# A change to a kernel

A Trainium2 kernel in Tile for eight cores. Each change is traced through the code before it is run; then its result is given, and at the end why.

## The inputs

From the reference program:

~~~python
D_MODEL = 1024
BATCH = 1
SEQ = 1024
DEPTH = 1
MEM_LEN = 256
HEAD_DIM = 64
Q_BLOCK = 128
EPS = 1e-6
SB_HEADS = 8
SB_WIDTH = SB_HEADS * HEAD_DIM
DIL_CONFIG = ((128, 1), (512, 4), (2048, 16))
N_DIL_GROUPS = 3
DIL_HEADS_PER_GROUP = 4
DIL_HEADS = N_DIL_GROUPS * DIL_HEADS_PER_GROUP
DIL_WIDTH = DIL_HEADS * HEAD_DIM
DIL_OUT_WIDTH = DIL_HEADS_PER_GROUP * HEAD_DIM
DIL_STREAM_KEYS = 128
ALIBI_MAX_BIAS = 8.0
MEM_HEADS = 4
MEM_HEAD_DIM = 128
MEM_WIDTH = MEM_HEADS * MEM_HEAD_DIM
N_BRANCHES = 3
IN_WIDTH = 3 * SB_WIDTH + 3 * DIL_WIDTH + MEM_WIDTH
IN_SPLITS = (SB_WIDTH, 2 * SB_WIDTH, 3 * SB_WIDTH,
             3 * SB_WIDTH + DIL_WIDTH, 3 * SB_WIDTH + 2 * DIL_WIDTH, 3 * SB_WIDTH + 3 * DIL_WIDTH)
PEER_HEADS = 8
PEER_KEYS = 128
PEER_EXPERTS = PEER_KEYS * PEER_KEYS
PEER_TOPK = 16
PEER_QDIM = 256
PEER_HALF = PEER_QDIM // 2
PEER_CHUNK = 128
kernel_name = 'hybrid_sb_dilated_mem_peer_block'
_drawn_inputs = setup_float32
def setup_float32(seed: int = 0) -> dict:
    key = jax.random.key(0)
    ks = jax.random.split(key, 24)
    D = D_MODEL
    def nrm(k, shape, scale):
        return jax.random.normal(k, shape, jnp.float32) * scale
    def gain(k, n):
        return 1.0 + 0.02 * jax.random.normal(k, (DEPTH, n), jnp.float32)
    return {
        'x': nrm(ks[0], (BATCH, SEQ, D), 1.0),
        'mem': nrm(ks[1], (BATCH, MEM_LEN, D), 1.0),
        'g_mix': gain(ks[2], D),
        'g_mem': gain(ks[3], D),
        'w_in': nrm(ks[4], (DEPTH, D, IN_WIDTH), D ** -0.5),
        'w_mem_kv': nrm(ks[5], (DEPTH, D, 2 * MEM_WIDTH), D ** -0.5),
        'g_q_dil': gain(ks[6], HEAD_DIM),
        'g_k_dil': gain(ks[7], HEAD_DIM),
        'g_q_mem': gain(ks[8], MEM_HEAD_DIM),
        'g_k_mem': gain(ks[9], MEM_HEAD_DIM),
        'w_o_sb': nrm(ks[10], (DEPTH, SB_WIDTH, D), SB_WIDTH ** -0.5),
        'w_o_dil': nrm(ks[11], (DEPTH, DIL_OUT_WIDTH, D), DIL_OUT_WIDTH ** -0.5),
        'w_o_mem': nrm(ks[12], (DEPTH, MEM_WIDTH, D), MEM_WIDTH ** -0.5),
        'w_gate': nrm(ks[13], (DEPTH, D, N_BRANCHES * D), D ** -0.5),
        'b_gate': nrm(ks[14], (DEPTH, N_BRANCHES * D), 0.02),
        'w_out': nrm(ks[15], (DEPTH, D, D), D ** -0.5),
        'g_ffn': gain(ks[16], D),
        'w_peer_q': nrm(ks[17], (DEPTH, D, PEER_HEADS * PEER_QDIM), D ** -0.5),
        'peer_subkeys': nrm(ks[18], (DEPTH, PEER_HEADS, 2, PEER_KEYS, PEER_HALF), PEER_HALF ** -0.5),
        'peer_u': nrm(ks[19], (DEPTH, PEER_EXPERTS, D), D ** -0.5),
        'peer_v': nrm(ks[20], (DEPTH, PEER_EXPERTS, D), (PEER_HEADS * PEER_TOPK) ** -0.5),
    }
def setup_float32(seed=0):
    import zlib
    import numpy as np
    out = dict(_drawn_inputs(seed))
    spreads = {}
    factors = {'g_mix': 5.316,
     'g_mem': 8.0,
     'g_q_dil': 8.0,
     'g_k_dil': 8.0,
     'g_q_mem': 8.0,
     'g_k_mem': 8.0,
     'b_gate': 8.0,
     'g_ffn': 42.388}
    for name, (base, spread) in spreads.items():
        noise = np.random.default_rng([zlib.crc32(name.encode()), seed]).standard_normal(out[name].shape)
        drawn = base * np.exp(spread * noise) if base else spread * noise
        out[name] = __import__('jax').numpy.asarray(drawn.astype(out[name].dtype))
    for name, factor in factors.items():
        out[name] = (out[name] * factor).astype(out[name].dtype)
    return out
def setup_inputs():
    return {k: jnp.asarray(v).astype(jnp.bfloat16) for k, v in setup_float32(0).items()}
~~~

## The kernel

This version passes the check below. Parts that the changes do not touch are left out, as marked.

~~~python
from collections import deque
import numpy as np
from concourse import mybir, bass
from concourse.kernels.custom_comms import mesh
F32 = mybir.dt.float32
F16 = mybir.dt.float16
BF = mybir.dt.bfloat16
F32R = mybir.dt.float32r
U32 = mybir.dt.uint32
AF = mybir.ActivationFunctionType
OP = mybir.AluOpType
AX = mybir.AxisListType
# ... lines 13 to 27 left out
    for par in range(2):
# ... lines 29 to 51 left out
def kernel(tc, ins, outs):
# ... lines 53 to 55 left out
    par = pid % 2
    opar = 1 - par
# ... lines 58 to 64 left out
    V, S, G, T, SY = nc.vector, nc.scalar, nc.gpsimd, nc.tensor, nc.sync
    x_in = ins["x"][0]
    w_in = ins["w_in"][0]
    persist = tc.tile_pool(name="persist", bufs=1)
    pp = persist.__enter__()
    psum = tc.tile_pool(name="ps", bufs=1, space=bass.MemoryType.PSUM)
    ps = psum.__enter__()
    def b1(dt=F32, shape=None):
        return ps.tile(shape or [128, 512], dt, tag="b1", name="b1", bufs=2)
    def f1(dt=F32, shape=None):
        return ps.tile(shape or [128, 512], dt, tag="f1", name="f1", bufs=2)
# ... lines 76 to 84 left out
    def after(a, b):
        tc.add_manual_dep(a.ins, b.ins.name, mybir.DependencyInfo(mybir.DependencyClass.NoSync, mybir.DependencyReason.DATA), reason="order")
# ... lines 87 to 92 left out
    proj_cm = tc.tile_pool(name="proj", bufs=1)
    jp = proj_cm.__enter__()
    gl0 = pp.tile([8, 128], BF, name="gl0")
    S.dma_start(out=gl0[:], in_=ins["g_mix"][0].rearrange("(k p) -> k p", p=128))
    c16 = pp.tile([128, 256], F16, name="c16")
    S.dma_start(out=c16[:], in_=c_d[:, :])
    xt = [jp.tile([128, 1024], BF, name=f"xt{i}", tag=f"xt{i}", bufs=1) for i in range(8)]
    xv = x_in.rearrange("(j b) d -> b j d", b=2)
    def ldx(i, eng):
        p_ = par if i < 4 else opar
        eng.dma_start(out=xt[i][:], in_=row(xv[bass.ds(p_, 1), (i % 4) * 128 : (i % 4) * 128 + 128, :]))
    for i in range(4):
        ldx(i, SY)
    wt = jp.tile([128, 8, 960], BF, name="wt")
    wv = jp.tile([128, 8, 192], BF, name="wv")
    def ldw(dst, col, n):
        SY.dma_start(out=dst, in_=w_in[:, bass.ds(col, n)].rearrange("(k p) c -> p k c", p=128))
# ... lines 110 to 120 left out
    sbm = ep.tile([128, 128], BF, name="sbm")
    slp = pp.tile([128, 4], F32, name="slp")
    for e in wcols:
        if e is None:
            for i in range(4, 8):
                ldx(i, SY)
            SY.dma_start(out=sbm[:], in_=row(sb_d[bass.ds(par, 1), :, :]))
# ... lines 128 to 130 left out
    xo = ep.tile([128, 1024], BF, name="xo")
    for b in range(2):
        SY.dma_start(
# ... lines 134 to 138 left out
    gl = pp.tile([32, 128], BF, name="gl")
    G.memset(gl[:], 0.0)
    SY.dma_start(out=gl[8:16, :], in_=ins["g_mem"][0].rearrange("(k p) -> k p", p=128))
    SY.dma_start(out=gl[16:24, :], in_=ins["g_ffn"][0].rearrange("(k p) -> k p", p=128))
    for h in range(2):
        SY.dma_start(out=gl[24:25, 64 * h : 64 * h + 64], in_=ins["g_q_dil"][0:1, :])
# ... lines 145 to 151 stand in the diff
    for i in range(2):
        SY.dma_start(
            out=wm[:, :, i * 128 : i * 128 + 128],
            in_=ins["w_mem_kv"][0][:, bass.ds(i * 512 + hd * 128, 128)].rearrange("(k p) c -> p k c", p=128),
        )
    gapt = ep.tile([128, 33 * 128], BF, name="gapt")
    SY.dma_start(out=gapt[:], in_=row(gaps_d[bass.ds(par, 1), :, :]))
    SY.dma_start(out=slp[:], in_=row(sl_d[bass.ds(hd, 1), :, :]))
    idh = c16[:, 0:128]
    iota = c16[:, 128:256]
    idb = pp.tile([128, 128], BF, name="idb")
    V.tensor_copy(idb[:], idh)
# ... lines 164 to 166 left out
    G.memset(ones[:], 1.0)
    blk = pp.tile([128, 128], F32, name="blk")
    G.memset(blk[:], 0.0)
    G.memset(blk[0:64, 0:64], 1.0)
    G.memset(blk[64:128, 64:128], 1.0)
    onesr = pp.tile([128, 256], F32R, name="onesr")
    G.tensor_copy(onesr[:, 0:128], ones[:])
    G.tensor_copy(onesr[:, 128:256], blk[:])
    ones_b = pp.tile([1, 128], BF, name="ones_b")
    G.memset(ones_b[:], 1.0)
    gf = pp.tile([128, 32], F32, name="gf")
    pg = b1(BF, [128, 8])
    T.transpose(pg[:], gl0[:], idb[0:8, 0:8])
    V.tensor_copy(gf[:, 0:8], pg[:])
    i16r = pp.tile([128, 16, 16], F16, name="i16r")
    G.tensor_copy(i16r[:], iota[:, 0:16].unsqueeze(2).to_broadcast([128, 16, 16]))
    mhalf = pp.tile([128, 1], F32, name="mhalf")
    G.memset(mhalf[:], -0.5)
    epst = pp.tile([128, 1], F32, name="epst")
    G.memset(epst[:], EPS)
    def rms(o, i):
        G.tensor_scalar(o, i, 1.0 / 1024, EPS, OP.mult, OP.add)
        G.tensor_tensor(o, o, mhalf[: o.shape[0], 0:1].to_broadcast(list(o.shape)), OP.pow)
# ... lines 190 to 196 left out
    QX = ep.tile([128, 2, 512], F32, name="QX")
    K2S = ep.tile([128, 512], F32, name="K2S")
    MQ = ep.tile([128, 512], F32, name="MQ")
    MK = ep.tile([128, 256], F32, name="MK")
    MV = ep.tile([128, 2, 128], F16, name="MV")
    QS = ep.tile([128, 8, 128], F32, name="QS")
    KS = ep.tile([128, 1024], F32, name="KS")
# ... lines 204 to 207 left out
    G.memset(sendB[64:128, :, 0:64], 0.0)
    G.memset(sendB[0:64, :, 0:64], 0.0)
    ssq = jp.tile([128, 16], F32, name="ssq")
    rst = jp.tile([128, 16], F32, name="rst")
    rbc = jp.tile([128, 1280], F32, name="rbc")
    hi = jp.tile([128, 8, 1024], F16, name="hi")
    lo = jp.tile([128, 8, 1024], F16, name="lo")
    def sumsq(i, t, eng):
        junk = jp.tile([128, 1024], F16, name="junk", tag="junk" + eng, bufs=1)
        if eng == "S":
# ... lines 218 to 225 stand in the diff
            V.tensor_scalar(dg[:], ident[:], rst[:, i0 + i : i0 + i + 1], None, OP.mult)
            T.matmul(pr[:, i * 128 : i * 128 + 128], lhsT=ones[:], rhs=dg[:], start=True, stop=True)
        V.tensor_copy(rbc[:, i0 * 128 : (i0 + n) * 128], pr[:, : n * 128])
    def feature_major(half):
        cs_ = slice(half * 512, half * 512 + 512)
        for k2 in range(4):
            pt = f1(BF, [128, 2, 512])
            for kk in range(2):
                k = k2 * 2 + kk
                for i in range(4):
                    T.transpose(pt[:, kk, i * 128 : i * 128 + 128], xt[half * 4 + i][:, k * 128 : k * 128 + 128], idb[:])
            for kk in range(2):
                k = k2 * 2 + kk
                S.activation(hi[:, k, cs_], pt[:, kk, :], AF.Copy, scale=gf[:, k : k + 1])
                V.scalar_tensor_tensor(lo[:, k, cs_], pt[:, kk, :], gf[:, k : k + 1], hi[:, k, cs_], OP.mult, OP.subtract)
    def project(a, m, half, two=True, ps_=b1):
        p_ = ps_()
        n = 0
        tot = 16 if two else 8
        for src in (hi, lo) if two else (hi,):
            for k in range(8):
                T.matmul(p_[:m, :], lhsT=wt[:, k, a : a + m], rhs=src[:, k, half * 512 : half * 512 + 512], start=(n == 0), stop=(n == tot - 1))
                n += 1
        return p_
    def scaled(dst, p_, half, m=128):
        V.tensor_tensor(dst, p_[:m, :], rbc[:m, half * 512 : half * 512 + 512], OP.mult)
    VKo = jp.tile([128, 512], F32, name="VKo")
    SVo = jp.tile([64, 512], F32, name="SVo")
    VST = jp.tile([64, 1024], F16, name="VST")
    feature_major(0)
    p0 = project(320, 128, 0)
    p1 = project(448, 128, 0)
    for i in range(4):
        sumsq(i, xt[i][:], "S")
    bcast(0, 4)
    scaled(QX[:, 0, :], p0, 0)
    scaled(K2S[:], p1, 0)
    feature_major(1)
    p2 = project(256, 64, 0, two=False)
    scaled(SVo[:], p2, 0, 64)
    p3 = project(832, 128, 1)
    for i in range(4, 8):
        sumsq(i, xt[i][:], "V" if i % 2 else "S")
# ... lines 269 to 296 stand in the diff
    F = deque()
    pend = []
    def flush():
        while pend:
            pend.pop(0)()
    def fill(k=1):
        for _ in range(k):
            if F:
                pe, ev = F.popleft()
                r = pe()
                flush()
                if ev:
                    pend.append(lambda ev=ev, r=r: ev(r))
            else:
# ... lines 311 to 320 stand in the diff
        st = {}
        def p1():
            st["p"] = f1()
            for k in range(8):
                T.matmul(st["p"][:, :], lhsT=wt[:, k, a : a + 128], rhs=hi[:, k, half * 512 : half * 512 + 512], start=(k == 0), stop=False)
# ... lines 326 to 328 left out
        F.append((p1, None))
        F.append((p2, lambda r: scaled(dst, st["p"], half)))
    def u_vd(i0):
        st = {}
        def pe():
            for i in (i0, i0 + 1):
                st[i] = f1()
                nn = 192 if i < 4 else 64
                for k in range(8):
# ... lines 338 to 343 stand in the diff
        for src in (mhi, mlo):
            for k in range(8):
                T.matmul(pk[:, 0:256], lhsT=wm[:, k, 0:128], rhs=src[:, k, :], start=(n == 0), stop=(n == 15))
                n += 1
        return pk
    def mv_pe():
        pv = f1()
        for i in range(2):
            for k in range(8):
                T.matmul(pv[:, i * 128 : i * 128 + 128], lhsT=mhi[:, k, i * 128 : i * 128 + 128], rhs=wm[:, k, 128:256], start=(k == 0), stop=(k == 7))
        return pv
    def mv_ev(pv):
        for i in range(2):
            S.activation(MV[:, i, :], pv[:, i * 128 : i * 128 + 128], AF.Copy, scale=rst[:, 8 + i : 9 + i])
    ho = jp.tile([128, 1024], F16, name="ho", tag="junkV", bufs=1)
    def hot_pe():
        pt = f1(F16, [128, 8, 128])
# ... lines 361 to 363 left out
    def hot_ev(pt):
        V.tensor_tensor(hoT[:], pt[:], gf[:, 0:8].unsqueeze(2).to_broadcast([128, 8, 128]), OP.mult)
    gws = {}
    bgs = {}
    def ldgw(cb):
        if cb < 6:
            gws[cb] = gwp.tile([128, 8, 512], BF, name="gw", bufs=2)
            bgs[cb] = gwp.tile([1, 512], BF, name="bg", bufs=2)
            SY.dma_start(out=bgs[cb][:], in_=ins["b_gate"][:, cb * 512 : cb * 512 + 512])
            SY.dma_start(out=gws[cb][:], in_=ins["w_gate"][0][:, cb * 512 : cb * 512 + 512].rearrange("(k p) c -> p k c", p=128))
    def u_gate(cb):
        def pe():
            p_ = f1()
            for k in range(8):
                T.matmul(p_[:], lhsT=hoT[:, k, :], rhs=gws[cb][:, k, :], start=(k == 0), stop=False)
            T.matmul(p_[:], lhsT=ones_b[0:1, :], rhs=bgs[cb][0:1, :], start=False, stop=True)
            ldgw(cb + 2)
            return p_
        F.append((pe, lambda p_: S.activation(gate[:, cb * 512 : cb * 512 + 512], p_[:], AF.Tanh, scale=0.5)))
    ldgw(0)
# ... lines 384 to 393 stand in the diff
        u_gate(cb)
    for i in range(0, 8, 2):
        u_vd(i)
# ... lines 397 to 409 stand in the diff
        if i not in sqs:
# ... lines 411 to 416 stand in the diff
    G.memset(zero1[:], 0.0)
    sbs = {}
# ... lines 419 to 434 stand in the diff
        mm, ss = sbs[n]
        cs = ap.tile([128, 1025], F32, name="cs", bufs=2)
        G.memset(cs[:, K : K + 1], 1.0)
        V.tensor_tensor_scan(
            out=cs[:, :K][:, ::-1], data0=mm[:, :K][:, ::-1], data1=zero1[:, 0:1].to_broadcast([128, K]),
            initial=1.0, op0=OP.mult, op1=OP.add,
        )
        a_ = ap.tile([128, 1024], F16, name="a", bufs=2)
        V.tensor_tensor(a_[:, :K], ss[:, :K], cs[:, 1 : K + 1], OP.mult)
        sbs[n] = a_
    def sb_tr(n):
        a_ = sbs[n]
        pt = b1(F16, [128, 8, 128])
# ... lines 448 to 450 left out
        S.copy(aT[:, : n + 1, :], pt[:, : n + 1, :])
        sbs[n] = aT
    def sb_pv(n):
        aT = sbs[n]
        po = b1(F32, [64, 128])
# ... lines 456 to 458 left out
    fill(1)
    sb_z(0)
    sb_z(1)
    V.tensor_scalar(ho[:], xo[:], rst[:, 10:11], None, OP.mult)
    fill(1)
    pt = b1(F16, [128, 8, 64])
# ... lines 465 to 468 left out
    for n in range(8):
        fill(1)
        sb_tr(n)
        if n + 2 < 8:
            sb_z(n + 2)
        if n + 1 < 8:
# ... lines 475 to 492 stand in the diff
        T.matmul(p_[:, :n], lhsT=omat, rhs=sqs[i][:, :n], start=True, stop=True)
# ... lines 494 to 510 stand in the diff
    wom = mp.tile([128, 4, 1024], BF, name="wom")
    skT = mp.tile([128, 16, 128], BF, name="skT")
    mg = mp.tile([128, 1024], F16, name="mg")
    rcS = mp.tile([64, 4, 128], F16, name="rcS")
    at_cm = tc.tile_pool(name="attn", bufs=1, reuse_waits="tile")
    ap = at_cm.__enter__()
# ... lines 517 to 553 stand in the diff
    SY.dma_start(out=wom[:], in_=ins["w_o_mem"][0].rearrange("(h p) c -> p h c", p=128))
    SY.dma_start(out=wout[:], in_=ins["w_out"][0].rearrange("(k p) c -> p k c", p=128))
    rv = recvA[:].rearrange("p (r b) c -> p r b c", b=2)
    def gated(b, h, p_):
        t_ = mg[:, h * 512 : h * 512 + 512] if b == 0 else ap.tile([128, 512], F16, name=f"yt{b}", tag=f"yt{b}", bufs=1)[:]
        V.scalar_tensor_tensor(t_, gate[:, b * 1024 + h * 512 : b * 1024 + h * 512 + 512], 1.0, p_[:], OP.add, OP.mult)
        if b:
            m_ = mg[:, h * 512 : h * 512 + 512]
            V.tensor_tensor(m_, m_, t_, OP.add)
    def u_ysb(h):
        def pe():
            p_ = f1()
            for r in range(8):
                lh = rcS[:, r // 2, :] if r % 2 else recvA[:, r, :]
# ... lines 568 to 582 stand in the diff
    def mem_s(n):
        p_ = b1()
        T.matmul(p_[:, 0:256], lhsT=MQ[:, n * 128 : n * 128 + 128], rhs=MK[:], start=True, stop=True)
        nm = ap.tile([128, 4], F32, name="nmm", bufs=2)
        V.tensor_reduce(nm[:, 0:1], p_[:, 0:256], AX.X, OP.max, negate=True)
        S.activation(pm[:, n, :], p_[:, 0:256], AF.Exp, bias=nm[:, 0:1], accum_out=nm[:, 1:2])
        return nm
    def mem_n(n, nm):
        V.reciprocal(nm[:, 2:3], nm[:, 1:2])
        V.tensor_scalar(pm[:, n, :], pm[:, n, :], nm[:, 2:3], None, OP.mult)
    cols = [0]
    for n in range(4):
        cols.append(cols[-1] + len(dil_blocks(n)) * 128)
    dst = {}
    def dil_s(n):
# ... lines 598 to 609 stand in the diff
            for oth in (0, 1):
                js = [b[2] for b in gb_ if b[1] == oth]
                if not js:
                    continue
                ks = QX[0:64, 1, :] if oth else (K01[0:64, :], K01[64:128, :], K2S[0:64, :])[g]
# ... lines 615 to 622 stand in the diff
        S.activation(p16[:, :W], sc[:, :W], AF.Exp, bias=nm[:, 0:1], accum_out=nm[:, 1:2])
        dst[n] = (nm, p16)
    def dil_n(n):
        nm, p16 = dst[n]
        W = len(dil_blocks(n)) * 128
        V.reciprocal(nm[:, 2:3], nm[:, 1:2])
        V.tensor_scalar(p16[:, :W], p16[:, :W], nm[:, 2:3], None, OP.mult)
    def dil_t(n):
        nm, p16 = dst[n]
        bl = dil_blocks(n)
        pT = ap.tile([128, 11, 128], F16, name="pT", bufs=2)
        for c in range(0, len(bl), 8):
            m = min(8, len(bl) - c)
            pt = b1(F16, [128, 8, 128])
            for j in range(m):
                T.transpose(pt[:, j, :], p16[:, (c + j) * 128 : (c + j) * 128 + 128], idh)
            S.copy(pT[:, c : c + m, :], pt[:, :m, :])
        dst[n] = pT
    def dil_pv(n):
        pT = dst[n]
        bl = dil_blocks(n)
        pod = b1(F32, [64, 128])
        for bi, (g, oth, j) in enumerate(bl):
            vv = Vo[:, j, :] if oth else Vd[:, j, g * 64 : g * 64 + 64]
# ... lines 647 to 700 stand in the diff
    V.tensor_copy(rcM[:].rearrange("p (r j) -> p r j", r=8), recvB[:, :, 64:128])
    for h in range(2):
        cs_ = slice(h * 512, h * 512 + 512)
# ... lines 704 to 714 stand in the diff
        for k in range(4):
            T.transpose(pt[:, k, :], mg[:, (h * 4 + k) * 128 : (h * 4 + k) * 128 + 128], idh)
        evac(mT[:, h * 4 : h * 4 + 4, :], pt[:])
    sm = rp.tile([128, 8], F32, name="sm")
    h2n = ap.tile([128, 1024], F16, name="h2n")
    for h in range(2):
        cs_ = slice(h * 512, h * 512 + 512)
        p_ = b1()
        for k in range(8):
# ... lines 724 to 730 stand in the diff
        V.tensor_scalar(h2n[:, c * 512 : c * 512 + 512], x1[:, c * 512 : c * 512 + 512], sm[:, 1:2], None, OP.mult)
        pt = b1(F16, [128, 4, 128])
        for k in range(4):
# ... lines 734 to 750 stand in the diff
    mid_cm.__exit__(None, None, None)
    gwp_cm.__exit__(None, None, None)
    early_cm.__exit__(None, None, None)
    late_cm = tc.tile_pool(name="late", bufs=1, reuse_waits="tile")
    lp = late_cm.__enter__()
    H2A = lp.tile([128, 8, 8, 128], F16, name="H2A")
    mesh.tile_mesh_allgather_device(tc, H2A[:], h2T[:], "R p k t -> S p R k t", replica_groups=RG)
    vt = lp.tile([128, 16, 1024], BF, name="vt")
    for j in range(4):
        SY.dma_start(out=vt[:, j * 4 : j * 4 + 4, :], in_=ins["peer_v"][0, j * 512 : j * 512 + 512, :].rearrange("(j p) d -> p j d", p=128))
# ... lines 761 to 764 left out
    def expert_act(j):
        p_ = b2()
        for tb in range(2):
            for k in range(8):
                T.matmul(p_[:, tb * 512 : tb * 512 + 512], lhsT=uT[:, k, j * 128 : j * 128 + 128], rhs=H2A[:, tb * 4 : tb * 4 + 4, k, :], start=(k == 0), stop=(k == 7))
        gel.append(S.activation(A[:, j, :].rearrange("p (q r t) -> p r q t", q=8, r=8), p_[:].rearrange("p (r q t) -> p r q t", r=8, q=8), AF.Gelu))
    for j in range(10):
        expert_act(j)
    tk_cm = tc.tile_pool(name="topk", bufs=1, reuse_waits="tile")
    tk = tk_cm.__enter__()
# ... lines 775 to 787 left out
    for j in range(16):
        top16(s16[:, j, :], i16[:, j, :], sc[:, j, :], 128, "tmp1")
        if j % 2:
            h = j // 2
            V.tensor_tensor(
                cand[:, h, :].rearrange("p (a b) -> p a b", a=16),
                s4[:, h, 0, :].unsqueeze(2).to_broadcast([128, 16, 16]),
                s4[:, h, 1, :].unsqueeze(1).to_broadcast([128, 16, 16]), OP.add,
# ... lines 796 to 827 left out
    pt = b1(F32, [128, 3, 128])
# ... lines 829 to 833 left out
    oh_cm = tc.tile_pool(name="oneh", bufs=1, reuse_waits="tile")
# ... lines 835 to 837 left out
    for q in range(4):
        ws = tk.tile([128, 128, 32], F16, name="ws", bufs=2)
        for t8 in range(4):
            t0 = q * 32 + t8 * 8
            oh = []
            for c in (1, 0):
                o_ = tk.tile([128, 128, 8], F16, name=f"oh{c}", bufs=2)
                V.tensor_tensor(o_[:], irep[:], IGT[:, c, t0 : t0 + 8].unsqueeze(1).to_broadcast([128, 128, 8]), OP.is_equal)
                oh.append(o_)
            o2, o1 = oh
            V.tensor_tensor(o1[:], o1[:], IGT[:, 2, t0 : t0 + 8].unsqueeze(1).to_broadcast([128, 128, 8]), OP.mult)
            for t4 in range(2):
                p_ = (b1 if t4 else f1)(F32, [128, 4, 128])
                for t in range(4):
                    T.matmul(p_[:, t, :], lhsT=o2[:, :, t4 * 4 + t], rhs=o1[:, :, t4 * 4 + t], start=True, stop=True)
                c0 = t8 * 8 + t4 * 4
                S.copy(ws[:, :, c0 : c0 + 4], p_[:].rearrange("p t i -> p i t"))
# ... lines 855 to 861 left out
    fin_cm = tc.tile_pool(name="fin", bufs=1, reuse_waits="tile")
    fp = fin_cm.__enter__()
    RS = fp.tile([128, 1024], F16, name="RS")
    fo = fp.tile([128, 1024], BF, name="fo")
    FA = fp.tile([128, 8, 1024], BF, name="FA")
    for q in range(4):
        for m in range(2):
# ... lines 869 to 871 left out
            for j8 in range(2):
                V.tensor_tensor(av[:, j8 * 8 : j8 * 8 + 8], av[:, j8 * 8 : j8 * 8 + 8], wv_[:, j8 * 8 : j8 * 8 + 8], OP.mult)
# ... lines 874 to 878 left out
            if qm < 7:
                S.copy(PT[:], p_[:])
            else:
                S.copy(PT[:, 0:512], p_[:, 0:512])
                after(V.tensor_copy(PT[:, 512:1024], p_[:, 512:1024]), add_)
            mesh.tile_mesh_reducescatter_device(tc, RS[qm * 16 : qm * 16 + 16, :], PT[:], "R (S t) c -> S t c", replica_groups=RG)
        sl_ = slice(q * 32, q * 32 + 32)
        add_ = V.tensor_tensor(fo[sl_, :], RS[sl_, :], x1[sl_, :], OP.add)
        mesh.tile_mesh_allgather_device(tc, FA[sl_], fo[sl_, :], "R p c -> S p R c", replica_groups=RG)
        j0 = (q % 2) * 32
# ... lines 889 to 893 stand in the diff
~~~

## The check

Each version is built for the chip and then run in the instruction-level simulator with its race detector on. The run must end, and the outputs must be finite and agree with the reference within bounds. A version can fail by a data race, a semaphore race, a deadlock, NaN or inf, wrong values, a read of memory that it has not written, or a refusal by the build. The simulator fills memory that was never written with NaN and refuses most reads of bytes that still belong to an earlier tile. Tile gives a tile its slot at its first write; tiles of one tag take their slots in the order in which the code first writes them, while other ready work may be reordered; a deadlock over slots is found when the kernel is built. The race detector takes semaphore waits and drains, with what follows from them, as order. Queue order serves between TensorE's matmuls and transposes, except in the row-tile case below; on another engine it does not order a compute instruction's write after an earlier compute instruction's read, whatever the distance. It also counts as data races, when nothing orders them, two engines on one PSUM bank and 32-partition quadrant, reads included; two matmuls from different row tiles of one tiling mode into one bank and quadrant; and two Pool instructions in which different Q7 cores both read or both write the same 16 partitions, the cores being counted from each operand's start partition. A wait on an engine's compute instruction covers its earlier compute instructions. Most reads of SBUF or PSUM bytes last written under another tensor's name are refused, padding included.

## Change 1, to the kernel above

~~~diff
--- before.py
+++ after.py
@@ -145,7 +145,7 @@
         SY.dma_start(out=gl[25:26, 64 * h : 64 * h + 64], in_=ins["g_k_dil"][0:1, :])
     SY.dma_start(out=gl[26:27, :], in_=ins["g_q_mem"][0:1, :])
     SY.dma_start(out=gl[27:28, :], in_=ins["g_k_mem"][0:1, :])
-    memt = [jp.tile([128, 1024], BF, name=f"memt{i}") for i in range(2)]
+    memt = [jp.tile([128, 1024], BF, name=f"memt{i}", tag=f"memt{i}", bufs=1) for i in range(2)]
     for i in range(2):
         SY.dma_start(out=memt[i][:], in_=ins["mem"][0, i * 128 : i * 128 + 128, :])
     wm = jp.tile([128, 8, 256], BF, name="wm")
@@ -218,8 +218,9 @@
             S.activation(junk[:], t, AF.Square, accum_out=ssq[:, i : i + 1])
         else:
             V.scalar_tensor_tensor(junk[:], t, 1.0, t, OP.mult, OP.mult, accum_out=ssq[:, i : i + 1])
-    def bcast(i0, n):
-        rms(rst[:, i0 : i0 + n], ssq[:, i0 : i0 + n])
+    def bcast(i0, n, with_rms=True):
+        if with_rms:
+            rms(rst[:, i0 : i0 + n], ssq[:, i0 : i0 + n])
         pr = f1()
         for i in range(n):
             dg = jp.tile([128, 128], F32, name="dg", bufs=2)
@@ -269,28 +270,10 @@
     bcast(4, 4)
     scaled(VKo[:], p3, 1)
     scaled(QX[:, 1, :], project(704, 128, 1), 1)
-    pg = f1(BF, [128, 32])
-    T.transpose(pg[:], gl[:], idb[0:32, 0:32])
-    V.tensor_copy(gf[:, 8:32], pg[:, 8:32])
-    V.tensor_scalar(gf[:, 24:25], gf[:, 24:25], 0.125, None, OP.mult)
-    V.tensor_scalar(gf[:, 26:27], gf[:, 26:27], float(128**-0.5), None, OP.mult)
-    mhi = jp.tile([128, 8, 256], F16, name="mhi")
-    mlo = jp.tile([128, 8, 256], F16, name="mlo")
-    for kk in range(2):
-        pt = f1(BF, [128, 4, 256])
-        for k in range(4):
-            for i in range(2):
-                c0 = (kk * 4 + k) * 128
-                T.transpose(pt[:, k, i * 128 : i * 128 + 128], memt[i][:, c0 : c0 + 128], idb[:])
-        for k4 in range(4):
-            k = kk * 4 + k4
-            S.activation(mhi[:, k, :], pt[:, k4, :], AF.Copy, scale=gf[:, 8 + k : 9 + k])
-            V.scalar_tensor_tensor(mlo[:, k, :], pt[:, k4, :], gf[:, 8 + k : 9 + k], mhi[:, k, :], OP.mult, OP.subtract)
     for i in range(2):
         sumsq(8 + i, memt[i][:], "S")
     sumsq(10, xo[:], "S")
-    bcast(8, 2)
-    rms(rst[:, 10:11], ssq[:, 10:11])
+    rms(rst[:, 8:11], ssq[:, 8:11])
     ET = mybir.EngineType
     man = tc.manual_schedule(engines={ET.PE, ET.Activation, ET.DVE, ET.SP})
     man.__enter__()
@@ -311,10 +294,14 @@
                 flush()
     def nat(p_):
         return bass.ds(p_, 512, step=2)
-    G.tensor_copy(KS[64:128, nat(par)], K2S[64:128, :])
-    G.tensor_copy(QS[64:128, :, 0:64], QX[64:128, 0, :].rearrange("p (n j) -> p n j", n=8))
-    S.copy(KS[64:128, nat(opar)], VKo[64:128, :])
-    G.tensor_copy(QS[64:128, :, 64:128], QX[64:128, 1, :].rearrange("p (n j) -> p n j", n=8))
+    for r0 in (64, 0):
+        rr_ = slice(r0, r0 + 64)
+        G.tensor_copy(KS[rr_, nat(par)], K2S[64:128, :])
+        (G.tensor_copy if r0 else V.tensor_copy)(QS[rr_, :, 0:64], QX[64:128, 0, :].rearrange("p (n j) -> p n j", n=8))
+    for r0 in (64, 0):
+        rr_ = slice(r0, r0 + 64)
+        S.copy(KS[rr_, nat(opar)], VKo[64:128, :])
+        (G.tensor_copy if r0 else V.tensor_copy)(QS[rr_, :, 64:128], QX[64:128, 1, :].rearrange("p (n j) -> p n j", n=8))
     G.tensor_copy(VST[0:64, nat(par)], SVo[:])
     S.copy(VST[0:64, nat(opar)], VKo[0:64, :])
     def u_project(a, half, dst):
@@ -338,6 +325,32 @@
                     T.matmul(st[i][:, :nn], lhsT=hi[:, k, i * 128 : i * 128 + 128], rhs=wv[:, k, :nn], start=(k == 0), stop=(k == 7))
                 S.activation(Vd[:, i, :] if i < 4 else Vo[:, i - 4, :], st[i][:, :nn], AF.Copy, scale=rst[:, i : i + 1])
         F.append((pe, None))
+    mhi = jp.tile([128, 8, 256], F16, name="mhi")
+    mlo = jp.tile([128, 8, 256], F16, name="mlo")
+    def gains_pe():
+        pg = f1(BF, [128, 32])
+        T.transpose(pg[:], gl[:], idb[0:32, 0:32])
+        return pg
+    def gains_ev(pg):
+        V.tensor_copy(gf[:, 8:32], pg[:, 8:32])
+        V.tensor_scalar(gf[:, 24:25], gf[:, 24:25], 0.125, None, OP.mult)
+        V.tensor_scalar(gf[:, 26:27], gf[:, 26:27], float(128**-0.5), None, OP.mult)
+    def u_memT(kk):
+        def pe():
+            pt = f1(BF, [128, 4, 256])
+            for k in range(4):
+                for i in range(2):
+                    c0 = (kk * 4 + k) * 128
+                    T.transpose(pt[:, k, i * 128 : i * 128 + 128], memt[i][:, c0 : c0 + 128], idb[:])
+            for k4 in range(4):
+                k = kk * 4 + k4
+                S.activation(mhi[:, k, :], pt[:, k4, :], AF.Copy, scale=gf[:, 8 + k : 9 + k])
+            return pt
+        def ev(pt):
+            for k4 in range(4):
+                k = kk * 4 + k4
+                V.scalar_tensor_tensor(mlo[:, k, :], pt[:, k4, :], gf[:, 8 + k : 9 + k], mhi[:, k, :], OP.mult, OP.subtract)
+        F.append((pe, ev))
     def mk_pe():
         pk = f1()
         n = 0
@@ -384,10 +397,14 @@
     ldgw(1)
     u_project(128, 0, K01[:])
     F.append((hot_pe, hot_ev))
+    F.append((gains_pe, gains_ev))
     u_project(0, 0, Q01[:])
+    u_memT(0)
     u_gate(0)
+    u_memT(1)
     u_gate(1)
     u_project(576, 0, MQ[:])
+    F.append((lambda: bcast(8, 2, False), None))
     u_gate(2)
     F.append((mk_pe, lambda pk: V.tensor_tensor(MK[:], pk[:, 0:256], rbc[:, 1024:1280], OP.mult)))
     for cb in range(3, 6):
@@ -397,13 +414,13 @@
     F.append((mv_pe, mv_ev))
     blkr = onesr[:, 128:256]
     norms = [
-        (MQ[:, :], 128, 512, 26, 128, onesr[:, 0:128]),
-        (MK[:, :], 128, 256, 27, 128, onesr[:, 0:128]),
         (K2S[:, :], 64, 512, 25, 64, blkr),
         (QX[:, 1, :], 64, 512, 25, 64, blkr),
         (QX[:, 0, :], 64, 512, 24, 64, blkr),
         (K01[:, :], 128, 512, 25, 64, blkr),
         (Q01[:, :], 128, 512, 24, 64, blkr),
+        (MQ[:, :], 128, 512, 26, 128, onesr[:, 0:128]),
+        (MK[:, :], 128, 256, 27, 128, onesr[:, 0:128]),
     ]
     sqs = {}
     def square(i):
@@ -411,6 +428,34 @@
             t, rows, n = norms[i][:3]
             sqs[i] = jp.tile([128, 512], F32R, name=f"sq{i}", tag=f"xt{i}", bufs=1)
             G.tensor_tensor(sqs[i][:, :n], t, t, OP.mult)
+    uts = {}
+    def ldut(j):
+        if j < 16:
+            if j < 4:
+                uts[j] = jp.tile([128, 1024], BF, name=f"ut{j}", tag=("memt0", "memt1", "xt7", "junkS")[j], bufs=1)
+            else:
+                uts[j] = mp.tile([128, 1024], BF, name="ut", tag="ut", bufs=3)
+            SY.dma_start(out=uts[j][:], in_=ins["peer_u"][0, j * 128 : j * 128 + 128, :])
+    ev_i = [0]
+    def u_evac(o, i):
+        ev_i[0] += 1
+        (S.copy if ev_i[0] % 2 and ev_i[0] > 5 else V.tensor_copy)(o, i)
+    def u_sk(c):
+        def pe():
+            pt = f1(BF, [128, 8, 128])
+            for j in range(8):
+                T.transpose(pt[:, j, :], sk[:, c * 8 + j, :], idb[:])
+            return pt
+        F.append((pe, lambda pt: u_evac(skT[:, c * 8 : c * 8 + 8, :], pt[:])))
+    def u_ut(j):
+        def pe():
+            pt = f1(BF, [128, 8, 128])
+            for k in range(8):
+                T.transpose(pt[:, k, :], uts[j][:, k * 128 : k * 128 + 128], idb[:])
+            if j >= 4:
+                ldut(j + 3)
+            return pt
+        F.append((pe, lambda pt: u_evac(uT[:, :, j * 128 : j * 128 + 128], pt[:])))
     sb_cm = tc.tile_pool(name="sbp", bufs=1)
     ap = sb_cm.__enter__()
     zero1 = pp.tile([128, 1], F32, name="zero1")
@@ -419,16 +464,17 @@
     def sb_z(n):
         K = 128 * (n + 1)
         z = b2()
-        for c in range(0, K, 512):
-            w = min(512, K - c)
-            last = c + w == K
-            T.matmul(z[:, c : c + w], lhsT=QS[64:128, n, :], rhs=KS[64:128, c : c + w], start=True, stop=not last)
-            if last:
-                T.matmul(z[:, K - 128 : K], lhsT=idb[:], rhs=sbm[:], start=False, stop=True)
+        H = K // 2 if n else K
+        for c in range(0, K, H):
+            r0 = 0 if c else 64
+            T.matmul(z[:, (c // H) * 512 : (c // H) * 512 + H], lhsT=QS[r0 : r0 + 64, n, :], rhs=KS[r0 : r0 + 64, c : c + H], start=True, stop=not (c + H == K))
+        m0 = H - 128 + (512 if n else 0)
+        T.matmul(z[:, m0 : m0 + 128], lhsT=idb[:], rhs=sbm[:], start=False, stop=True)
+        zv = z[:].rearrange("p (b c) -> p b c", b=2)[:, : K // H, :H]
         mm = ap.tile([128, 1024], F32, name="mm", bufs=2)
-        S.activation(mm[:, :K], z[:, :K], AF.Sigmoid, scale=-0.125)
+        S.activation(mm[:, :K].rearrange("p (b c) -> p b c", c=H), zv, AF.Sigmoid, scale=-0.125)
         ss = ap.tile([128, 1024], F16, name="ss", bufs=2)
-        S.activation(ss[:, :K], z[:, :K], AF.Sigmoid, scale=0.125)
+        S.activation(ss[:, :K].rearrange("p (b c) -> p b c", c=H), zv, AF.Sigmoid, scale=0.125)
         sbs[n] = (mm, ss)
     def sb_scan(n):
         K = 128 * (n + 1)
@@ -475,18 +521,24 @@
             sb_scan(n + 1)
         fill(1)
         sb_pv(n)
-        if n < 3:
-            square(2 + n)
+        if n < 4:
+            square(n)
+        if 3 <= n < 7:
+            ldut(n - 3)
         if n == 5:
+            square(4)
             square(5)
-            square(6)
     mesh.tile_mesh_alltoall_device(tc, recvA[:], sendA[:], replica_groups=RG)
-    while len(F) > 5:
+    while len(F) > 3:
         fill(1)
     flush()
     sb_cm.__exit__(None, None, None)
+    right_cm = tc.tile_pool(name="right", bufs=1, reuse_waits="tile", side="right")
+    uT = right_cm.__enter__().tile([128, 8, 2048], BF, name="uT")
     for i in range(7):
         square(i)
+    for j in range(4):
+        u_ut(j)
     rr = []
     for i, (t, rows, n, gcol, dim, omat) in enumerate(norms):
         p_ = b1()
@@ -494,17 +546,18 @@
         r_ = jp.tile([128, 512], F32, name=f"rr{i}", tag=f"xt{i}", bufs=1)
         S.activation(r_[:rows, :n], p_[:rows, :n], AF.Ln, scale=1.0 / dim, bias=epst[:rows, :])
         rr.append(r_)
-        if i:
+        if i == 3:
             fill(1)
+    while F:
+        fill(1)
     flush()
     for i, (t, rows, n, gcol, dim, omat) in enumerate(norms):
         r_ = rr[i]
         S.activation(r_[:rows, :n], r_[:rows, :n], AF.Exp, scale=-0.5)
         V.scalar_tensor_tensor(t[:rows], t[:rows], gf[:rows, gcol : gcol + 1], r_[:rows, :n], OP.mult, OP.mult)
     proj_cm.__exit__(None, None, None)
-    right_cm = tc.tile_pool(name="right", bufs=1, reuse_waits="tile", side="right")
-    rp = right_cm.__enter__()
-    uT = rp.tile([128, 8, 2048], BF, name="uT")
+    right2_cm = tc.tile_pool(name="right2", bufs=1, reuse_waits="tile", side="right")
+    rp = right2_cm.__enter__()
     x1 = rp.tile([128, 1024], F32, name="x1")
     mid_cm = tc.tile_pool(name="mid", bufs=1, reuse_waits="tile")
     mp = mid_cm.__enter__()
@@ -517,37 +570,12 @@
     pm = ap.tile([128, 4, 256], F16, name="pm")
     pmT = ap.tile([128, 2, 512], F16, name="pmT")
     sk = ap.tile([128, 16, 128], BF, name="sk")
-    utt = [ap.tile([128, 1024], BF, name="ut", tag="ut", bufs=4) for _ in range(4)]
     rw_cm = tc.tile_pool(name="rightw", bufs=1, reuse_waits="tile", side="right")
     rw = rw_cm.__enter__()
     wo = rw.tile([128, 8, 1024], BF, name="wo")
     wout = rw.tile([128, 8, 1024], BF, name="wout")
     SY.dma_start(out=sk[:], in_=ins["peer_subkeys"][0].rearrange("h t k d -> k (h t) d"))
-    uts = {}
-    def ldut(j):
-        if j < 16:
-            uts[j] = utt[j] if j < 4 else ap.tile([128, 1024], BF, name="ut", tag="ut", bufs=4)
-            SY.dma_start(out=uts[j][:], in_=ins["peer_u"][0, j * 128 : j * 128 + 128, :])
-    ev_i = [0]
-    def u_evac(o, i):
-        ev_i[0] += 1
-        (S.copy if ev_i[0] % 2 else V.tensor_copy)(o, i)
-    def u_sk(c):
-        def pe():
-            pt = f1(BF, [128, 8, 128])
-            for j in range(8):
-                T.transpose(pt[:, j, :], sk[:, c * 8 + j, :], idb[:])
-            return pt
-        F.append((pe, lambda pt: u_evac(skT[:, c * 8 : c * 8 + 8, :], pt[:])))
-    def u_ut(j):
-        def pe():
-            pt = f1(BF, [128, 8, 128])
-            for k in range(8):
-                T.transpose(pt[:, k, :], uts[j][:, k * 128 : k * 128 + 128], idb[:])
-            ldut(j + 4)
-            return pt
-        F.append((pe, lambda pt: u_evac(uT[:, :, j * 128 : j * 128 + 128], pt[:])))
-    for j in range(4):
+    for j in range(4, 7):
         ldut(j)
     SY.dma_start(out=wo[0:64, :, :], in_=ins["w_o_sb"][0].rearrange("(h p) c -> p h c", p=64))
     SY.dma_start(out=wo[64:128, 0:4, :], in_=ins["w_o_dil"][0].rearrange("(h p) c -> p h c", p=64))
@@ -568,15 +596,13 @@
                 T.matmul(p_[:], lhsT=lh, rhs=wo[0:64, r, h * 512 : h * 512 + 512], start=(r == 0), stop=(r == 7))
             return p_
         F.append((pe, lambda p_: gated(0, h, p_)))
-    for j in range(4):
-        u_ut(j)
-    u_sk(0)
-    u_sk(1)
-    for j in range(4, 12):
+    for j in range(4, 10):
         u_ut(j)
     u_ysb(0)
     u_ysb(1)
-    for j in range(12, 16):
+    u_sk(0)
+    u_sk(1)
+    for j in range(10, 16):
         u_ut(j)
     V.tensor_copy(rcS[:, :, 0:64], rv[:, :, 1, 64:128])
     V.tensor_copy(rcS[:, :, 64:128], rv[:, :, 1, 0:64])
@@ -598,12 +624,13 @@
         bl = dil_blocks(n)
         W = len(bl) * 128
         sc = ap.tile([128, 1408], F32, name="dsc", bufs=2)
-        off = 0
         pz = b2()
-        for g in range(3):
+        parts = []
+        for g in (0, 1, 2):
             gb_ = [b for b in bl if b[0] == g]
             w = len(gb_) * 128
-            p_ = b1() if g == 1 else pz[:, (g // 2) * 512 : (g // 2) * 512 + 512]
+            off = sum(1 for b in bl if b[0] < g) * 128
+            p_ = b1()[:, :w] if g == 1 else pz[:, (g // 2) * 512 : (g // 2) * 512 + w]
             rows = (slice(0, 64), slice(64, 128), slice(0, 64))[g]
             qs = (Q01[0:64, :], Q01[64:128, :], QX[0:64, 0, :])[g]
             o2 = 0
@@ -615,8 +642,9 @@
                 ww = len(js) * 128
                 T.matmul(p_[:, o2 : o2 + ww], lhsT=qs[:, n * 128 : n * 128 + 128], rhs=ks[:, js[0] * 128 : js[0] * 128 + ww], start=True, stop=True)
                 o2 += ww
-            V.scalar_tensor_tensor(sc[:, off : off + w], gapt[:, cols[n] + off : cols[n] + off + w], slp[:, g : g + 1], p_[:, :w], OP.mult, OP.add)
-            off += w
+            parts.append((g, off, w, p_))
+        for g, off, w, p_ in parts:
+            V.scalar_tensor_tensor(sc[:, off : off + w], gapt[:, cols[n] + off : cols[n] + off + w], slp[:, g : g + 1], p_, OP.mult, OP.add)
         nm = ap.tile([128, 4], F32, name="nm", bufs=2)
         V.tensor_reduce(nm[:, 0:1], sc[:, :W], AX.X, OP.max, negate=True)
         p16 = ap.tile([128, 1408], F16, name="p16", bufs=2)
@@ -647,54 +675,56 @@
             T.matmul(pod[:], lhsT=vv, rhs=pT[:, bi, :], start=(bi == 0), stop=(bi == len(bl) - 1))
         S.copy(sendB[64:128, 2 * n : 2 * n + 2, 0:64], pod[:].rearrange("p (r j) -> p r j", r=2))
     nms = []
-    for n in range(4):
-        nms.append(mem_s(n))
-        if n >= 1:
-            mem_n(n - 1, nms[n - 1])
     dil_s(3)
+    dil_s(2)
+    nms.append(mem_s(0))
+    dil_n(3)
+    fill(2)
+    dil_t(3)
+    nms.append(mem_s(1))
+    mem_n(0, nms[0])
+    dil_s(1)
+    dil_pv(3)
+    dil_n(2)
+    fill(1)
+    nms.append(mem_s(2))
+    mem_n(1, nms[1])
+    dil_t(2)
+    dil_s(0)
+    dil_pv(2)
+    dil_n(1)
+    nms.append(mem_s(3))
+    mem_n(2, nms[2])
+    dil_t(1)
+    fill(1)
+    dil_n(0)
     mem_n(3, nms[3])
+    dil_pv(1)
     pt = b1(F16, [128, 2, 512])
     for n in range(4):
         for j in range(2):
             T.transpose(pt[:, j, n * 128 : n * 128 + 128], pm[:, n, j * 128 : j * 128 + 128], idh)
     S.copy(pmT[:], pt[:])
-    fill(2)
-    dil_s(2)
-    dil_n(3)
+    dil_t(0)
+    fill(1)
     p_ = b1()
     for j in range(2):
         T.matmul(p_[:], lhsT=MV[:, j, :], rhs=pmT[:, j, :], start=(j == 0), stop=(j == 1))
     S.copy(sendB[:, :, 64:128], p_[:].rearrange("p (r j) -> p r j", r=8))
-    fill(1)
-    dil_t(3)
-    fill(2)
-    dil_s(1)
-    dil_n(2)
-    dil_pv(3)
-    fill(1)
-    dil_t(2)
-    fill(2)
-    dil_s(0)
-    dil_n(1)
-    dil_pv(2)
-    fill(1)
-    dil_t(1)
-    dil_n(0)
-    fill(1)
-    dil_pv(1)
-    dil_t(0)
-    fill(1)
     dil_pv(0)
     mesh.tile_mesh_alltoall_device(tc, recvB[:], sendB[:], replica_groups=RG)
-    while F:
+    while len(F) > 4:
         fill(1)
     flush()
     at_cm.__exit__(None, None, None)
     post_cm = tc.tile_pool(name="post", bufs=1, reuse_waits="tile")
     ap = post_cm.__enter__()
-    wpq = [ap.tile([128, 8, 512], BF, name=f"wpq{c}", tag="wpq", bufs=3) for c in range(4)]
-    for c in range(4):
+    wpq = {}
+    def ldwpq(c):
+        wpq[c] = ap.tile([128, 8, 512], BF, name=f"wpq{c}", tag="wpq", bufs=3)
         SY.dma_start(out=wpq[c][:], in_=ins["w_peer_q"][0][:, c * 512 : c * 512 + 512].rearrange("(k p) c -> p k c", p=128))
+    for c in range(3):
+        ldwpq(c)
     rcD = ap.tile([128, 512], F16, name="rcD")
     rcM = ap.tile([128, 512], F16, name="rcM")
     V.tensor_copy(rcD[64:128, :].rearrange("p (r j) -> p r j", r=8), recvB[64:128, :, 0:64])
@@ -704,11 +734,17 @@
         p_ = b1()
         for r in range(4):
             T.matmul(p_[:], lhsT=rcD[64:128, 128 * r : 128 * r + 128], rhs=wo[64:128, r, cs_], start=(r == 0), stop=(r == 3))
-        gated(1, h, p_)
+        if h == 0:
+            gated(1, h, p_)
+        else:
+            gated(2, 0, pm_)
+            gated(1, h, p_)
         p_ = b1()
         for r in range(4):
             T.matmul(p_[:], lhsT=rcM[:, 128 * r : 128 * r + 128], rhs=wom[:, r, cs_], start=(r == 0), stop=(r == 3))
-        gated(2, h, p_)
+        pm_ = p_
+    gated(2, 1, pm_)
+    fill(1)
     mT = ap.tile([128, 8, 128], F16, name="mT")
     for h in range(2):
         pt = b1(F16, [128, 4, 128])
@@ -724,7 +760,8 @@
             T.matmul(p_[:], lhsT=mT[:, k, :], rhs=wout[:, k, cs_], start=(k == 0), stop=(k == 7))
         V.scalar_tensor_tensor(x1[:, cs_], p_[:], 0.5, xo[:, cs_], OP.mult, OP.add)
         S.activation(h2n[:, cs_], x1[:, cs_], AF.Square, accum_out=sm[:, 2 + h : 3 + h])
-    V.tensor_tensor(sm[:, 0:1], sm[:, 2:3], sm[:, 3:4], OP.add)
+    fill(2)
+    G.tensor_tensor(sm[:, 0:1], sm[:, 2:3], sm[:, 3:4], OP.add)
     rms(sm[:, 1:2], sm[:, 0:1])
     h2T = rp.tile([128, 8, 128], F16, name="h2T")
     for c in range(2):
@@ -734,17 +771,26 @@
             T.transpose(pt[:, k, :], h2n[:, (c * 4 + k) * 128 : (c * 4 + k) * 128 + 128], idh)
         V.tensor_tensor(h2T[:, c * 4 : c * 4 + 4, :], pt[:], gf[:, 16 + c * 4 : 20 + c * 4].unsqueeze(2).to_broadcast([128, 4, 128]), OP.mult)
     sc = rp.tile([128, 16, 128], F32, name="psc")
+    qts = {}
+    def scores(c):
+        p_ = f1(F32, [128, 4, 128])
+        for j in range(4):
+            T.matmul(p_[:, j, :], lhsT=qts[c][:, j, :], rhs=skT[:, c * 4 + j, :], start=True, stop=True)
+        S.copy(sc[:, c * 4 : c * 4 + 4, :], p_[:])
+    fill(1)
     for c in range(4):
-        qT = ap.tile([128, 4, 128], F16, name="qT", bufs=2)
+        qts[c] = ap.tile([128, 4, 128], F16, name="qT", bufs=2)
         p_ = b1(F32, [128, 4, 128])
         for j in range(4):
             for k in range(8):
                 T.matmul(p_[:, j, :], lhsT=wpq[c][:, k, j * 128 : j * 128 + 128], rhs=h2T[:, k, :], start=(k == 0), stop=(k == 7))
-        S.copy(qT[:], p_[:])
-        p_ = b1(F32, [128, 4, 128])
-        for j in range(4):
-            T.matmul(p_[:, j, :], lhsT=qT[:, j, :], rhs=skT[:, c * 4 + j, :], start=True, stop=True)
-        S.copy(sc[:, c * 4 : c * 4 + 4, :], p_[:])
+        S.copy(qts[c][:], p_[:])
+        if c == 0:
+            ldwpq(3)
+            flush()
+        else:
+            scores(c - 1)
+    scores(3)
     man.__exit__(None, None, None)
     post_cm.__exit__(None, None, None)
     rw_cm.__exit__(None, None, None)
@@ -889,5 +935,5 @@
         SY.dma_start(
             out=out[0].rearrange("(r j b) d -> b j r d", b=2, r=8)[q // 2][j0 : j0 + 32], in_=FA[sl_, :, :]
         )
-    for cm in (fin_cm, late_cm, right_cm, psum, persist):
+    for cm in (fin_cm, late_cm, right2_cm, right_cm, psum, persist):
         cm.__exit__(None, None, None)
~~~

### Trace

**Step 1. Hunks, in order.**
- `memt` gets tags `memt0/1`, bufs=1.
- `bcast` can skip `rms`; one `rms(8:11)` replaces two.
- Gains and mem transposes leave the prologue for queue `F` (PSUM `f1`, `mhi`, `mlo`, `gf`).
- `KS`/`QS` partitions 0-63 are filled from partitions 64-127 on Pool, DVE and ACT.
- `F` order and `norms` order change, so tags `xt{i}` hold other squares.
- `ut0..3` go to jp tags `memt0`, `memt1`, `xt7`, `junkS`; later ones to `mp`, bufs=3.
- `sb_z` splits K into halves, one per bank of `z`, from row tiles 64 and 0.
- `square`/`ldut` move; `uT` opens on the right before `proj` closes.
- Attention is reordered; `dil_s` collects `parts`.
- Four `F` units run on into the post section; `wpq` loads, `gated`, `scores` and the `sm` add move.

**Step 2. The queue, numbered.** project(128) 1-2, hot 3, gains 4, project(0) 5-6, memT0 7, gate0 8, memT1 9, gate1 10, project(576) 11-12, bcast 13, gate2 14, mk 15, gates 3-5 16-18, four `u_vd` 19-22, mv 23. Two fills precede the loop and two run per trip, so trip n takes units 3+2n and 4+2n. Lines 465-468 are left out; an additional fill there would only move units earlier.

**Step 3. Are moved values written before they are read?** `fill` calls `pe()`, then flushes the earlier evacuation.
- `gains_ev` runs in fill 5; memT0 reads `gf[:, 8+k]` in fill 7.
- bcast writes `rbc[:, 1024:1280]` in fill 13; MK's evacuation reads it in fill 16. Its `rst[:, 8:10]` comes from `rms(rst[:, 8:11], ssq[:, 8:11])`, after all three sums.
- `mlo` for kk=1 is written in fill 10; mk reads it in fill 15.
- K01 is evacuated in fill 3, Q01 in 7 and MQ in 13. `square(3)` falls at the end of n=3 (after fill 10); `square(4)` and `square(5)` at the end of n=5 (after fill 14).
- `square(6)` (MK) comes after the loop.

Each read follows its write in traced order, so Tile sees true dependencies.

**Step 4. Can a reused jp slot be taken while its old tile still has readers to come?** `ldut(0)` is traced at the end of n=3. The last reads of `memt0` and `memt1` are unit 9, the first fill of that same trip. `ldut(1)` follows at n=4. `xt7` was last read by `feature_major(1)` and `sumsq(7)`, and squares use only xt0..xt6. `junkS` last served `sumsq(10)`. Sizes are all 2048 B. Only one trip's margin separates memT1 from `ldut(0)`, but it suffices: the DMA waits on transposes already queued.

**Step 5. `f1`, two slots.** Each unit opens one tile while at most one awaits evacuation. For bcast: the 576 projection holds one slot, gate1's slot was read by the flush in fill 11, and bcast takes that. `u_vd` opens two, but its own activation frees the first, and gate5-then-vd existed before. After `while len(F) > 3` and `flush()`, vd(4) starts with none pending. No slot cycle.

**Step 6. `sb_z`.** n=0: H=128, one matmul from rows 64-127 with stop=False, mask at column 0. n=1: H=128; row tile 64 fills bank 0, row tile 0 fills bank 1 at 512, mask at 512. n=7: H=512, each half exactly one bank, mask at 896..1023, which is K-128..K. Do different row tiles meet in a bank? The PSUM page says of row tiles that software must synchronise them in one bank. Here `(c // H) * 512` keeps them apart. The mask matmul is full height, another tiling mode, as in the old code. A slot's next `z` waits on sigmoids that waited on the earlier matmuls. `zv` takes `[:, :K // H, :H]`, so no unwritten columns are read, and `mm[:, :K]` regains natural order.

**Step 7. The copies to partitions 0-63.** Each has one tensor input, so no two-input quadrant question arises. `KS[0:64]` receives both parities (Pool, then ACT) and `QS[0:64]` both column halves (DVE). Both matmul operands share r0. For Pool, cores count from the operand start: both K2S reads start at 64 (same cores), and writes at 64 and 0 are disjoint. `square` later reads K2S from partition 0, but K2S, QX1 and QX0 keep trips 0, 1, 2 as before. The additional K2S read precedes the Pool write `QS[64:128, :, 64:128]` that PE waits on, so any wait reaching Pool through PE covers it too. For trip 0, whether such a wait reaches Pool cannot be read off fully.

**Step 8. `uT` before `proj` closes.** It needs 32 KiB while proj lives, just after sbp (roughly 28 KiB) closes. `ep` has hidden tiles, so no total can be formed. `right2` stacks above `right`, and the exits run right2 then right. `ut0..3` are transposed under `while F: fill(1)` before `proj_cm.__exit__`.

**Step 9. Attention rings of two.** `p16`: dil_s(1) follows dil_t(3), and dil_s(0) follows dil_t(2). `pT`: dil_t(1) follows dil_pv(3), and dil_t(0) follows dil_pv(2). `nm`: dil_s(1) follows dil_n(3), and dil_s(0) follows dil_n(2). `nmm`: mem_s(2) follows mem_n(0), and mem_s(3) follows mem_n(1). Every dil_n precedes its dil_t; pm's transposes follow mem_n(3). In `dil_s`, offsets count blocks of lower groups, which equals the old running sum.

**Step 10. Later F units.** There are sixteen: ut4-9, ysb0-1, sk0-1, ut10-15. `while len(F) > 4` leaves ut12-15, so `sk`, which lives in the closed pool, is done. Their tiles are in `mp`; `ldut(j+3)` ends at j=12 with tile 15, each load following the transposes of the slot it takes. Post fills are 1+2+1=4, and the last evacuation flushes at c=0, before `scores(0)`.

**Step 11. Post.** `b1`: at h=1, C takes A's slot after `gated(1,0)`; `gated(2,0,pm_)` frees B before D. `ldwpq(3)` follows the c=0 matmuls. `scores(c-1)` reads `qts` within two buffers. The `sm` add is SBUF-only on Pool with the same cores as `rms`. Space: at lost 8 KiB, mid gained 6, so post holds 6 KiB more than before; the limit cannot be summed.

**Step 12. Weighing.** No order, slot or value fault is found. The riskiest new access is the load of `ut0` over `memt0`, closed by unit 9 falling in trip 3 before `if 3 <= n < 7: ldut(n - 3)`; next are the two row tiles, closed by the separate banks. Space for `uT` beside proj stays open. The forecast is a pass, with a build refusal for space as the main alternative.

Verdict before the run: it passes the check (chance of passing: 77 in 100).

### Result

The version passed the check.

## Why change 1 passed

A near version deadlocked:

~~~text
concourse.bass_interp.DeadlockException: Deadlock detected!
Tile wpq3_1530 (needed by I-1534, InstDMACopy from kernel.py::709) is waiting for a slot of tag 'wpq' of pool 'post' (bufs=3); all of that tag's slots are held by wpq0_1527, wpq1_1528, wpq2_1529.
If the tiles on a line above must be live at the same time, raise bufs= for their tag or give some of them another tag.
Core 0, ins I-1581, InstDMACopy from kernel.py::421 deadlocked waiting for instruction I-1534, InstDMACopy from kernel.py::709 to start in instruction I-1581
Core 0, ins I-1659, InstMatmult from kernel.py::437 deadlocked waiting for instruction I-1581, InstDMACopy from kernel.py::421 to complete in instruction I-1659
[cut]
~~~

From that version to this one (the hunks that bear on the fault; 15 others are left out):

~~~diff
--- before.py
+++ after.py
@@ -705,7 +720,10 @@
     post_cm = tc.tile_pool(name="post", bufs=1, reuse_waits="tile")
     ap = post_cm.__enter__()
-    wpq = [ap.tile([128, 8, 512], BF, name=f"wpq{c}", tag="wpq", bufs=3) for c in range(4)]
-    for c in range(4):
+    wpq = {}
+    def ldwpq(c):
+        wpq[c] = ap.tile([128, 8, 512], BF, name=f"wpq{c}", tag="wpq", bufs=3)
         SY.dma_start(out=wpq[c][:], in_=ins["w_peer_q"][0][:, c * 512 : c * 512 + 512].rearrange("(k p) c -> p k c", p=128))
+    for c in range(3):
+        ldwpq(c)
     rcD = ap.tile([128, 512], F16, name="rcD")
     rcM = ap.tile([128, 512], F16, name="rcM")
@@ -769,4 +787,5 @@
         S.copy(qts[c][:], p_[:])
         if c == 0:
+            ldwpq(3)
             flush()
         else:
~~~

The likeliest break is the SP queue around `wpq`. Its tag has `bufs=3`, so the fourth load must wait for the `wpq0` slot, which only the c=0 projection matmuls release. The change moves work into that window: `while len(F) > 4` leaves ut12 to ut15, and the ut12 unit calls `ldut(15)` after the post pool opens. SP is in `manual_schedule`, so a held load blocks those behind it.

The near version traced all four loads in `for c in range(4):` before those fills. Its message shows the circle: `wpq3_1530` waits for a slot, the load I-1581 waits for I-1534 to start, and the matmul I-1659 waits for I-1581. Those last two are likely the load of ut15 and its transposes. PE reaches c=0 only after them, so `wpq0` is never released.

Here `for c in range(3):` takes only free slots, and `ldwpq(3)` stands under `if c == 0:`, after the c=0 matmuls and every `ldut`. SP order becomes wpq0 to wpq2, ut15, wpq3, with nothing PE needs first behind the held load. The starting kernel could load four at once because `while F:` emptied the queue before the post pool. The rule comes from the message and the code.

On a chip. No chip run of this version is shown, and a pass in the simulator leaves that open.

The trace in hindsight. Step 11's "`ldwpq(3)` follows the c=0 matmuls" states the deciding line, and Step 10 correctly leaves ut12 to ut15 with tile 15 loaded last. Neither joins them: the SP order of `ldut(15)` against the fourth `wpq` load was not examined, and Step 12 ranks `ut0` over `memt0` as riskiest.

Step 4 is false in "Only one trip's margin separates memT1 from `ldut(0)`": unit 9 is the first fill of n=3 and `ldut(0)` ends n=3, so they share a trip. Its conclusion stands.

The result settles the space doubts of Steps 8 and 11 and the Pool doubt of Step 7 for this check. Step 2's numbering spans left-out lines, as it says of 465-468; Step 8's sbp size rested partly on a left-out tile.

To carry over. When queued work carrying its own loads is moved past a batch of loads on one in-order DMA queue, check whether any load in the batch waits for a slot that is freed only after that queued work has run.
